# A change to a kernel

A Trainium2 kernel in Tile. Each change is traced through the code before it is run; then its result is given, and at the end why.

## The inputs

From the reference program:

~~~python
D_MODEL = 2048
BATCH = 1
SEQ = 256
DEPTH = 2
N_EVEN = (DEPTH + 1) // 2
N_ODD = DEPTH // 2
N_MEM = 256
ROPE_THETA = 500000.0
ROT_FRAC = 4
EPS = 1e-6
Q_BLOCK = 128
MLA_HEADS = 8
MLA_Q_RANK = 512
MLA_KV_RANK = 256
MLA_NOPE = 128
MLA_ROPE = 64
MLA_V = 128
MOBA_HEADS = 8
MOBA_DH = 128
MOBA_BLOCK = 256
MOBA_TOPK = 3
MOBA_QCHUNK = 32
SWA_HEADS = 16
SWA_KV_HEADS = 2
SWA_DH = 64
SWA_WINDOW = 128
DIL_HEADS = 6
DIL_DH = 128
DIL_PATTERNS = ((128, 1), (512, 4), (2048, 16))
MEM_HEADS = 4
MEM_DH = 128
MEMQ_W = MEM_HEADS * MEM_DH
EVEN_VW = MLA_HEADS * MLA_V + MOBA_HEADS * MOBA_DH + MEMQ_W
EVEN_SPLITS = (MLA_Q_RANK, MLA_KV_RANK, MLA_ROPE, 3 * MOBA_HEADS * MOBA_DH, MEMQ_W, EVEN_VW)
EVEN_IN = sum(EVEN_SPLITS)
ODD_VW = SWA_HEADS * SWA_DH + DIL_HEADS * DIL_DH + MEMQ_W
ODD_SPLITS = ((SWA_HEADS + 2 * SWA_KV_HEADS) * SWA_DH, 3 * DIL_HEADS * DIL_DH, MEMQ_W, ODD_VW)
ODD_IN = sum(ODD_SPLITS)
GRID_W = 64
CTX_LEN = 256
N_MIXERS = 2
N_LRU = (DEPTH + 1) // 2
def setup_inputs(seed=0):
    out = dict(first_inputs(seed))
    for name, value in second_inputs(seed + 1).items():
        if name != "x":
            out[name + "_2"] = value
    return out
def setup_inputs(seed=0):
    import zlib
    import numpy as np
    out = dict(_drawn_inputs(seed))
    spreads = {}
    factors = {'ev_norm_g': 8.0,
     'ev_q_norm_g': 8.0,
     'ev_kv_norm_g': 8.0,
     'ev_mem_norm_g': 8.0,
     'od_norm_g': 8.0,
     'od_sinks': 33.362,
     'od_mem_norm_g': 8.0,
     'final_norm_g': 2.807,
     'lru_conv_b_2': 3.117,
     'lru_gate_b_2': 25.695,
     'att_q_norm_2': 8.0,
     'att_k_norm_2': 8.0,
     'att_lambda_2': 6.981,
     'att_subln_2': 4.822}
    for name, (base, spread) in spreads.items():
        noise = np.random.default_rng([zlib.crc32(name.encode()), seed]).standard_normal(out[name].shape)
        drawn = base * np.exp(spread * noise) if base else spread * noise
        out[name] = __import__('jax').numpy.asarray(drawn.astype(out[name].dtype))
    for name, factor in factors.items():
        out[name] = (out[name] * factor).astype(out[name].dtype)
    return out
~~~

## The kernel

This version passes the check below. Parts that the changes do not touch are left out, as marked.

~~~python
import math
import numpy as np
import concourse.bass as bass
import concourse.tile as tile
from concourse import mybir
F32 = mybir.dt.float32
F32R = mybir.dt.float32r
BF16 = mybir.dt.bfloat16
I32 = mybir.dt.int32
AF = mybir.ActivationFunctionType
ALU = mybir.AluOpType
AX = mybir.AxisListType
P = 128
T = 256
D = 2048
KT = 16
EPS = 1e-6
RAW, MRAW, LATER, AHEAD, AHEAD2 = 4, 2, 0, 1000, 1000
FILL = [2, 2, 2, 1, 2, 2, 2, 1, 1, 2, 3]
HB = 8
SWAP16 = [(i + 16) % 32 for i in range(32)]
SWAP8 = [i + 8 if i < 8 else i - 8 if i < 16 else i for i in range(32)]
# ... lines 23 to 29 stand in the diff
for _name, _w in _VEC:
    _VOFF[_name] = (_n, _n + _w)
    _n += _w
NVEC = _n
class Stream:
# ... lines 35 to 38 left out
    def block(self, i):
        c, j = divmod(i, self.per)
        if c != self.cur:
            self.h, self.l = self.k.load_split(self.ap[c], self.pool)
            self.cur = c
        s = slice(j * self.width, (j + 1) * self.width)
        return self.h[:, s], self.l[:, s]
class Kern:
# ... lines 47 to 49 left out
    def load_split(self, src, pool=None):
        nc = self.nc
        n = src.shape[1]
        raw = self.wp.tile([P, n], F32, tag="raw", bufs=RAW, name="raw")
        nc.sync.dma_start(raw, src)
        if pool is None:
            h = self.wp.tile([P, n], F32R, tag="wh", bufs=3, name="wh")
            l = self.wp.tile([P, n], F32R, tag="wl", bufs=3, name="wl")
        else:
            h, l = (pool.tile([P, n], F32R, tag=t, bufs=1, name=t) for t in ("gh", "gl"))
        with self.tc.high_priority(offset=AHEAD):
            nc.scalar.activation(h, raw, AF.Copy)
            nc.vector.tensor_sub(l, raw, h.bitcast(F32))
        return h, l
    def ps(self, tag, shape=(P, 512)):
        bufs = {"A": 4, "S": 2, "B": 2}[tag]
        return self.pp.tile(list(shape), F32, tag=tag, bufs=bufs, name="ps" + tag)
    def vec(self, name, i=None, n=1):
        o, e = _VOFF[name]
        return self.vecs[:, o:e] if i is None else self.vecs[:, o + i:o + i + n]
# ... lines 70 to 73 left out
    def big(self, shape, name):
        return self.yp.tile(list(shape), F32, tag="y", bufs=16, name=name)
# ... lines 76 to 80 left out
    def proj(self, st, u, acts, n=T):
        p = self.ps("A")
        kt = len(acts)
        for k in range(kt):
            wh, wl = st.block(u * kt + k)
            xh, xl = acts[k]
            self.mm3(p[:, 0:n], wh, wl, xh, xl, k == 0, k == kt - 1)
        return p
    def proj_tok(self, st, g, acts, width, ready=None):
        ps = [self.ps("A"), self.ps("A")]
        kt = len(acts) or KT
        for k in range(kt):
            if ready is not None:
                ready(k)
            wh, wl = st.block(g * kt + k)
            xh, xl = acts[k]
            for t in range(2):
                s = slice(t * P, (t + 1) * P)
                self.mm3(ps[t][:, 0:width], xh[:, s], xl[:, s], wh, wl, k == 0, k == kt - 1)
        return ps
    def scaled_split(self, x2, gcols):
# ... lines 102 to 104 left out
        for i in range(2):
            nc.scalar.activation(h[:, i], x2[:, i], AF.Copy, scale=gcols[i])
            nc.vector.scalar_tensor_tensor(l[:, i], x2[:, i], gcols[i], hf[:, i], ALU.mult, ALU.subtract)
        return [(h[:, i], l[:, i]) for i in range(2)]
    def plain_split(self, y2):
        nc = self.nc
        h, l = self.act_pair()
        nc.scalar.activation(h, y2, AF.Copy)
        nc.vector.tensor_sub(l, y2, h.bitcast(F32))
        return [(h[:, i], l[:, i]) for i in range(2)]
    def sq_acc(self, acc, x, first, scale=1.0):
# ... lines 116 to 119 left out
            s = self.gp.tile([P, T], F32, tag="sq", bufs=2, name="sq")
            nc.scalar.activation(s, x, AF.Square, scale=scale)
            nc.vector.tensor_add(acc, acc, s)
    def sq_last(self, x, scale=1.0):
        s = self.gp.tile([P, T], F32, tag="sq", bufs=2, name="sq")
        self.nc.scalar.activation(s, x, AF.Square, scale=scale)
# ... lines 126 to 128 left out
    def rsqrt(self, y, v, w):
        nc = self.nc
        with self.tc.high_priority(offset=AHEAD2):
            nc.vector.tensor_scalar(y.bitcast(I32), v.bitcast(I32), 1, 0x7FFFFFFF, ALU.logical_shift_right, ALU.bitwise_xor)
            nc.vector.tensor_scalar_mul(y, y, 2.0 ** -65 / 1.4735)
            for _ in range(3):
                nc.vector.tensor_mul(w, y, y)
                nc.vector.scalar_tensor_tensor(w, w, -0.5, v, ALU.mult, ALU.mult)
                nc.vector.scalar_tensor_tensor(y, w, 1.5, y, ALU.add, ALU.mult)
    def col_sums(self, out, accs):
        for t in range(2):
            for i, acc in enumerate(accs):
                self.nc.tensor.matmul(out[:, t:t + 1], acc[:, t * P:(t + 1) * P], self.ones[:, 0:1],
                                      start=i == 0, stop=i == len(accs) - 1)
    def spread(self, out, col):
        self.nc.tensor.transpose(out, col.broadcast_to([P, P]), self.ident)
    def small(self):
        return self.gp.tile([P, 3, 12], F32, tag="small", bufs=4, name="small")
    def rstd(self, accs, n, pool, tag, bufs):
        nc = self.nc
        p = self.ps("S")
        self.col_sums(p, accs)
        r = pool.tile([P, T + 2], F32, tag=tag, bufs=bufs, name="rstd")
        sm = self.small()
# ... lines 153 to 159 left out
    def rope(self, out, p, c, s, rows, mask, tmp):
        nc = self.nc
        nc.vector.tensor_mul(out, p, c)
        nc.vector.stream_shuffle(tmp[0:rows], p[0:rows], mask)
        nc.vector.tensor_mul(tmp[0:rows], tmp[0:rows], s[0:rows])
        nc.vector.tensor_add(out[0:rows], out[0:rows], tmp[0:rows])
# ... lines 166 to 176 left out
    def mod_steps(self):
        nc = self.nc
        for i in range(2):
            for lo, hi in ((0, 16), (16, 24)):
                rs = 1 if i and lo else 2
                for q in range(4):
                    cb = self.gp.tile([P, 2, 512], F32, tag="cb", bufs=1, name="cb")
                    nc.sync.dma_start(cb, self.crow[q].unsqueeze(0).broadcast_to([P, 2, 512]))
                    for pair in range(lo, hi):
                        raw = self.wp.tile([P, 2, 512], F32, tag="mraw", bufs=MRAW, name="mraw")
                        nc.sync.dma_start(raw, self.a["mod_w"][i, q, pair])
                        with self.tc.high_priority(offset=-LATER):
                            for o in range(2):
                                for r in range(rs):
                                    junk = self.gp.tile([P, 512], BF16, tag="junk", bufs=1, name="junk")
                                    nc.vector.scalar_tensor_tensor(
                                        junk, raw[:, o], 1.0, cb[:, r], ALU.mult, ALU.mult,
                                        accum_out=self.part[:, 2 * pair + o, r, q:q + 1])
# ... lines 195 to 200 left out
    def fill(self, n):
        self.due += n
        while self.done + 1 <= self.due + 1e-6:
            self.done += 1
            next(self.filler, None)
    def fill_to(self, n):
        self.due = max(self.due, n)
        self.fill(0)
    def softmax_cols(self, S, P_, cuts, scale, tp, sink=None, mult=None):
        nc = self.nc
        st = tp.tile([P, 8], F32, tag="st", bufs=4, name="st")
# ... lines 212 to 215 left out
        for t, (c0, c1) in enumerate(cuts):
            nc.scalar.activation(P_[:, c0:c1], S[:, c0:c1], AF.Exp, bias=nb[:, t:t + 1], scale=scale,
                                 accum_out=None if mult is not None else l[:, t:t + 1])
# ... lines 219 to 233 left out
        for qt, (c0, c1) in enumerate(self.CAUSAL):
# ... lines 235 to 237 left out
    def pt_causal(self, P_, tp):
# ... lines 239 to 242 left out
        pt = tp.tile([P, 512], F32, tag="pt", bufs=2, name="pt")
# ... lines 244 to 255 left out
        nc.scalar.activation(th, g, AF.Tanh, scale=0.5)
# ... lines 257 to 259 left out
        self.ys = [self.big([P, 2, T], f"y{j}") for j in range(n)]
    def y_put(self, u, o, sg):
        self.nc.vector.scalar_tensor_tensor(self.ys[u // 2][:, u % 2], o, 0.5, sg, ALU.mult, ALU.mult)
    def mem_kv(self, name, stk, stv, tp, rb):
        nc = self.nc
        acc = self.new_acc()
        acts = []
        def ready(k):
# ... lines 268 to 270 left out
                raw = self.wp.tile([P, HB * 128], F32, tag="raw", bufs=RAW, name="raw")
# ... lines 272 to 280 left out
        ps = self.proj_tok(stv, 0, acts, 512, ready)
# ... lines 282 to 288 left out
    def mem_head(self, h, q, km, vm, tp):
        nc = self.nc
        S = self.ps("S")
        for t in range(2):
            nc.tensor.matmul(S[:, t * T:(t + 1) * T], q[:, t * P:(t + 1) * P], km[h // 2][:, h % 2], start=True, stop=True)
        P_ = tp.tile([P, 512], F32, tag="P", bufs=2, name="Pm")
        self.softmax_cols(S, P_, ((0, T), (T, 2 * T)), 128 ** -0.5, tp)
        t_ = self.ps("B")
        for kt in range(2):
# ... lines 298 to 300 left out
        pt = tp.tile([P, 512], F32, tag="pt", bufs=2, name="ptm")
        nc.scalar.activation(pt, t_, AF.Copy)
        o = self.ps("B")
        for kt in range(2):
# ... lines 305 to 308 left out
        acts = []
# ... lines 310 to 319 left out
    def layer0(self):
        nc, tc = self.nc, self.tc
        S = lambda n, w=128: Stream(self, self.a[n], w)
        with tc.tile_pool(name="t0", bufs=2) as tp:
# ... lines 324 to 331 left out
            tabs = tp.tile([P, 4, T], F32, tag="tabs", bufs=1, name="tabs")
# ... lines 333 to 343 left out
            st = S("ev_a")
# ... lines 345 to 361 left out
            kpe, kp, tmp = (tp.tile([P, T], F32, tag=t, bufs=b, name=t) for t, b in (("kpe", 1), ("tmp", 2), ("tmp", 2)))
# ... lines 363 to 366 left out
            stv = S("ev_vb", 512)
# ... lines 368 to 392 left out
            for h in range(8):
                qk = []
                for i in range(2):
# ... lines 396 to 398 left out
                    tmp = tp.tile([P, T], F32, tag="tmp", bufs=2, name="tmp")
                    self.rope(t, p[:, 0:T], tabs[:, 0], tabs[:, 1], 32, SWAP16, tmp)
                    qk.append(t)
                Sp = self.ps("S")
                self.scores_causal(Sp, [qk], mask)
                P_ = tp.tile([P, 512], F32, tag="P", bufs=2, name="P")
                self.softmax_cols(Sp, P_, self.CAUSAL, 128 ** -0.5, tp)
                pt = self.pt_causal(P_, tp)
# ... lines 407 to 412 left out
            stk, stv, stq = S("ev_uk"), S("ev_uv", 512), S("ev_uq")
# ... lines 414 to 418 left out
            for h in range(8):
                if h % 2 == 0:
                    qr = tp.tile([P, T], F32, tag="qr", bufs=2, name="qr")
                    p = self.proj(stq, h // 2 * 3, aq)
                    tmp = tp.tile([P, T], F32, tag="tmp", bufs=2, name="tmp")
# ... lines 424 to 430 left out
                Sp = self.ps("S")
                s = slice(64 * (h % 2), 64 * (h % 2) + 64)
                self.scores_causal(Sp, [(qn, kn), (qr[s], kpe[s])], mask)
                P_ = tp.tile([P, 512], F32, tag="P", bufs=2, name="P")
                self.softmax_cols(Sp, P_, self.CAUSAL, 192 ** -0.5, tp)
                pt = self.pt_causal(P_, tp)
# ... lines 437 to 447 left out
    def layer1(self, acts, acc):
        nc, tc = self.nc, self.tc
        S = lambda n, w=128: Stream(self, self.a[n], w)
        with tc.tile_pool(name="t1", bufs=2) as tp:
# ... lines 452 to 455 left out
            mult = tp.tile([P, 384], F32, tag="mult", bufs=1, name="mult")
# ... lines 457 to 459 left out
            tabs = rt
            for i in range(4):
                nc.vector.tensor_mul(tabs[:, i], rt[:, i], R)
            st = S("od_a")
# ... lines 464 to 467 left out
            tmp = tp.tile([P, T], F32, tag="tmp", bufs=2, name="tmp")
# ... lines 469 to 479 left out
                raw = self.wp.tile([P, HB * 128], F32, tag="raw", bufs=RAW, name="raw")
# ... lines 481 to 503 left out
            for pr in range(8):
# ... lines 505 to 507 left out
                tmp = tp.tile([P, T], F32, tag="tmp", bufs=2, name="tmp")
                self.rope(q, p[:, 0:T], tabs[:, 2], tabs[:, 3], P, SWAP8, tmp)
                pts = []
                for i in range(2):
                    s = slice(64 * i, 64 * i + 64)
                    Sp = self.ps("S")
                    self.scores_causal(Sp, [(q[s], kc[s])], masks[:, 0])
                    P_ = tp.tile([P, 512], F32, tag="P", bufs=2, name="P")
# ... lines 516 to 524 left out
            for h in range(6):
                qk = []
                for i in range(2):
# ... lines 528 to 530 left out
                    tmp = tp.tile([P, T], F32, tag="tmp", bufs=2, name="tmp")
                    self.rope(t, p[:, 0:T], tabs[:, 0], tabs[:, 1], 32, SWAP16, tmp)
                    qk.append(t)
                Sp = self.ps("S")
                self.scores_causal(Sp, [qk], masks[:, 1])
                P_ = tp.tile([P, 512], F32, tag="P", bufs=2, name="P")
                self.softmax_cols(Sp, P_, self.CAUSAL, 128 ** -0.5, tp, mult=mult)
                pt = self.pt_causal(P_, tp)
# ... lines 539 to 574 left out
    def lru(self, yacts):
        nc, tc = self.nc, self.tc
        S = lambda n, w=128: Stream(self, self.a[n], w)
        acts2 = [self.act_pair() for _ in range(KT)]
        with tc.tile_pool(name="t2", bufs=2) as tp:
# ... lines 580 to 593 left out
            p = self.ps("S")
            self.col_sums(p[:, 0:2], [accx, last[0]])
            self.col_sums(p[:, 2:4], [accg, last[1]])
            sm = self.small()
# ... lines 598 to 602 left out
            p = self.ps("S")
            for i in range(4):
                self.spread(p[:, i * P:(i + 1) * P], y[:, i:i + 1])
            r0, r = self.new_acc(), tp.tile([P, T], F32, tag="T", bufs=7, name="r")
# ... lines 607 to 614 left out
            flat = lambda h: h.rearrange("p a t -> p (a t)")
# ... lines 616 to 618 left out
            nc.vector.tensor_scalar_mul(gb, self.vec("gate_b"), 0.5)
            st, sg_ = S("lru_a"), Stream(self, self.a["lru_g"], 128, tp)
            cw = self.vec("conv_w")
            hs = {}
            first = [self.ps("A"), self.ps("A")]
            blocks = [st.block(i) for i in range(2 * KT)]
            for half in range(2):
                for i in range(2):
                    for k in range(KT):
                        h, l = acts2[k]
                        wh, wl = blocks[i * KT + k]
# ... lines 630 to 632 left out
            def chan(j):
# ... lines 634 to 654 left out
                for d in range(2):
                    ts = []
                    for g in range(2):
                        pg = self.ps("SB"[d])
                        wh, wl = sg_.block(4 * j + 2 * d + g)
                        self.mm3(pg, wh, wl, xh, xl, True, True)
                        t_ = tp.tile([P, 512], F32, tag="T", bufs=7, name="T")
# ... lines 662 to 665 left out
                    m = tp.tile([P, 512], F32, tag="T", bufs=7, name="m")
                    e = tp.tile([P, 512], F32, tag="T", bufs=7, name="e")
                    c4, c8 = (cf[:, z, d * KT + j:d * KT + j + 1] for z in range(2))
                    nc.scalar.activation(m, tr, AF.Tanh, scale=c4, bias=c4)
                    nc.scalar.activation(e, tr, AF.Exp, scale=c4, bias=c4)
                    nc.scalar.activation(tr, tr, AF.Exp, scale=c8, bias=c8)
                    nc.vector.scalar_tensor_tensor(tr, tr, 1.0, m, ALU.add, ALU.mult)
                    nc.scalar.activation(tr, tr, AF.Sqrt, scale=-0.25)
                    nc.vector.scalar_tensor_tensor(ti, ti, 1.0, xc, ALU.add, ALU.mult)
                    nc.vector.tensor_mul(ti, ti, tr)
                    if d == 0:
                        nc.vector.tensor_tensor_scan(h, e, ti, 0.0, ALU.mult, ALU.add)
                    else:
                        for a in range(2):
                            rv = lambda z: z[:, a * T:(a + 1) * T][:, ::-1]
                            nc.vector.tensor_tensor_scan(rv(m), rv(e), rv(ti), 0.0 if a == 0 else m[:, 0:1],
                                                         ALU.mult, ALU.add)
                        nc.vector.tensor_add(h, h, m)
            def gate(j):
                nonlocal u
                p = self.proj(st, u, acts, 512)
                u += 1
                th = tp.tile([P, 512], F32, tag="T", bufs=7, name="th")
                nc.scalar.activation(th, p, AF.Tanh, scale=0.5)
                nc.vector.scalar_tensor_tensor(th, th, 1.0, p, ALU.add, ALU.mult)
                nc.vector.scalar_tensor_tensor(hs[j], hs[j], 0.5, th, ALU.mult, ALU.mult)
            for kind, j in LRU_ORDER:
                chan(j) if kind == "u" else gate(j)
                if kind == "g":
                    nc.vector.scalar_tensor_tensor(xk(j), xk(j), gf[:, j:j + 1], r0, ALU.mult, ALU.mult)
                self.fill(FILL[8])
            yacts = []
            for j in range(KT):
                h, l = (flat(z) for z in self.act_pair())
                nc.scalar.activation(h, hs[j], AF.Copy)
                nc.vector.tensor_sub(l, hs[j], h.bitcast(F32))
                yacts.append((h, l))
        return yacts
    def lru_coef(self, tp):
        nc = self.nc
        lam = self.vec("lam")
        cf = self.cp.tile([P, 2, 32], F32, name="cf")
        w = tp.tile([P, 4, 32], F32, tag="T", bufs=7, name="cfw")
        a, s, s2, r = (w[:, i] for i in range(4))
        nc.scalar.activation(a, lam, AF.Abs)
        nc.scalar.activation(a, a, AF.Exp, scale=-1.0)
# ... lines 712 to 720 left out
        nc.vector.tensor_scalar(a, lam, -1.0, 0.0, ALU.mult, ALU.max)
        nc.vector.scalar_tensor_tensor(r, r, 2.0, a, ALU.mult, ALU.add)
# ... lines 723 to 725 left out
    def diff(self, cx, accx, accc):
        nc, tc = self.nc, self.tc
        S = lambda n, w=128: Stream(self, self.a[n], w)
        lam_init = 0.8 - 0.6 * math.exp(-0.3)
        acts2 = [self.act_pair() for _ in range(KT)]
        with tc.tile_pool(name="t3", bufs=2) as tp:
            g2 = self.vec("n2_g", 16, 16)
            p = self.ps("S")
            self.col_sums(p[:, 0:2], accx)
            self.col_sums(p[:, 2:4], accc)
            sm = self.small()
            v, w, y = (sm[:, i, 0:4] for i in range(3))
            nc.vector.tensor_scalar(v, p[:, 0:4], 1.0 / D, EPS, ALU.mult, ALU.add)
            self.rsqrt(y, v, w)
            p = self.ps("S")
            for i in range(4):
                self.spread(p[:, i * P:(i + 1) * P], y[:, i:i + 1])
            r = tp.tile([P, 2 * T], F32, tag="R", bufs=1, name="r")
            nc.scalar.activation(r, p, AF.Copy)
            self.fill_to(161)
            Al, Bl = self.mod_cols(1, 0, g2)
            Ac, Bc = self.mod_cols(1, 1, g2)
            for k in range(KT):
                self.mod_prep(acts2, 0, [k], lambda k: self.xs[k // 2][:, k % 2], r[:, 0:T], Al, Bl, tp, "e", 4)
                self.mod_prep(acts2, 1, [k], lambda k: cx[k // 2][:, k % 2], r[:, T:2 * T], Ac, Bc, tp, "e", 4)
            res = self.dp.tile([P, 8, 2 * T], F32, name="res")
            for j in range(8):
                nc.sync.dma_start(res[:, j], flat_(self.xs[j]))
# ... lines 754 to 763 stand in the diff
            nl = self.cp.tile([P, 4], F32, name="nl")
            nc.vector.tensor_mul(w[:, 0], lv[:, 0:64], lv[:, 64:128])
            nc.vector.tensor_mul(w[:, 1], lv[:, 128:192], lv[:, 192:256])
            nc.vector.tensor_reduce(nl[:, 0:2], w, AX.X, ALU.add)
            nc.scalar.activation(nl[:, 0:2], nl[:, 0:2], AF.Exp)
            nc.vector.tensor_sub(nl[:, 2:3], nl[:, 1:2], nl[:, 0:1])
            nc.vector.tensor_scalar_add(nl[:, 2:3], nl[:, 2:3], -lam_init)
# ... lines 771 to 839 stand in the diff
                    Sc = [self.ps("S"), self.ps("S")]
                    for c in range(2):
# ... lines 842 to 854 stand in the diff
                    nc.vector.tensor_mul(sm[:, 5:6], sm[:, 5:6], neglam)
                    nc.vector.tensor_scalar_mul(es[1], es[1], sm[:, 5:6])
                    nc.vector.scalar_tensor_tensor(es[0], es[0], sm[:, 4:5], es[1], ALU.mult, ALU.add)
                    t_ = self.ps("B")
                    for kt in range(4):
                        s = slice(kt * P, (kt + 1) * P)
                        nc.tensor.transpose(t_[:, s], es[0][:, s], self.ident)
# ... lines 862 to 882 stand in the diff
                u += 1
                th = tp.tile([P, T], F32, tag="th", bufs=1, name="th")
# ... lines 885 to 902 stand in the diff
            for j in range(8):
                self.xs[j] = self.xp.tile([P, 2, T], F32, tag="x", bufs=8, name="x")
                nc.sync.dma_start(flat_(self.xs[j]), res[:, j])
        return yacts
    def main(self):
        nc, tc = self.nc, self.tc
        S = lambda n, w=128: Stream(self, self.a[n], w)
        cp = self.cp
        self.ident = cp.tile([P, P], F32, name="ident")
        self.identb = cp.tile([P, P], BF16, name="identb")
        self.halves = cp.tile([P, P], F32, name="halves")
# ... lines 914 to 921 left out
        acc, acts = self.new_acc(), []
        def each0(u, x):
            self.sq_acc(acc, x, u == 0)
            if u % 2:
                acts.extend(self.scaled_split(self.xs[u // 2], [self.vec("od_g", u - 1), self.vec("od_g", u)]))
# ... lines 927 to 931 left out
        self.fill_to(97)
        cx = self.load_ctx()
        accx, accc = self.new_acc(), self.new_acc()
        st = S("lru_wo")
        for u in range(KT):
            p = self.proj(st, u, yacts, 512)
            x, c = self.xs[u // 2][:, u % 2], cx[u // 2][:, u % 2]
            nc.vector.scalar_tensor_tensor(x, p[:, T:512], self.mod_gate(0, 0, u), x, ALU.mult, ALU.add)
            nc.vector.scalar_tensor_tensor(c, p[:, 0:T], self.mod_gate(0, 1, u), c, ALU.mult, ALU.add)
            if u < KT - 1:
                self.sq_acc(accx, x, u == 0)
                self.sq_acc(accc, c, u == 0)
                self.fill(FILL[9])
            else:
                accx, accc = [accx, self.sq_last(x)], [accc, self.sq_last(c)]
# ... lines 947 to 953 stand in the diff
            x = self.xs[u // 2][:, u % 2]
            nc.vector.scalar_tensor_tensor(x, p[:, 0:T], self.mod_gate(1, 0, u), x, ALU.mult, ALU.add)
            nc.sync.dma_start(self.out[u], x)
    def dump_x(self):
        for u in range(KT):
# ... lines 959 to 966 stand in the diff
        LRU_ORDER.append(("u", _j + 2))
    LRU_ORDER.append(("g", _j))
def body(tc, a, out, dump=None):
    k = Kern(tc, a, out)
    k.dump = dump
    with tc.tile_pool(name="cp", bufs=1) as cp, \
            tc.tile_pool(name="wp", bufs=4) as wp, \
            tc.tile_pool(name="ap", bufs=16) as ap, \
            tc.tile_pool(name="yp", bufs=16) as yp, \
            tc.tile_pool(name="xp", bufs=8) as xp, \
            tc.tile_pool(name="gp", bufs=2) as gp, \
            tc.tile_pool(name="dp", bufs=1, space=bass.MemoryType.DRAM) as dp, \
            tc.tile_pool(name="pp", bufs=2, space=bass.MemoryType.PSUM) as pp:
        k.cp, k.wp, k.ap_, k.yp, k.xp, k.gp, k.dp, k.pp = cp, wp, ap, yp, xp, gp, dp, pp
        k.main()
def _units(w, cols=None):
    if cols is not None:
        w = w[:, cols]
    k, n = w.shape
    b = w.reshape(k // P, P, n // P, P).transpose(2, 0, 1, 3).reshape(-1, HB, P, P)
    return np.ascontiguousarray(b.transpose(0, 2, 1, 3)).reshape(-1, P, HB * P)
def _wide(w, width):
    k, n = w.shape
    per = HB * P // width
    b = w.reshape(k // P, P, n // width, width).transpose(2, 0, 1, 3).reshape(-1, per, P, width)
    return np.ascontiguousarray(b.transpose(0, 2, 1, 3)).reshape(-1, P, per * width)
def _feat(x):
    t, f = x.shape
    return np.ascontiguousarray(x.T.reshape(f // P, P, t).transpose(1, 0, 2)).reshape(P, -1)
def _cols(v):
    v = np.asarray(v)
    return v.reshape(-1, v.shape[-1] // P, P).transpose(2, 0, 1).reshape(P, -1)
def _rng(*spans):
    return np.concatenate([np.arange(a, b) for a, b in spans])
def _rope_tables():
    f32 = np.float32
    t = np.arange(T, dtype=f32)
    def ang(rot):
        inv = f32(1.0) / (f32(500000.0) ** (np.arange(0, rot, 2, dtype=f32) / f32(rot)))
        return (t[None, :] * inv.astype(f32)[:, None]).astype(f32)
    def fill(rows):
        c, s = np.ones((P, T), f32), np.zeros((P, T), f32)
        for p, (a, sign) in rows.items():
            c[p], s[p] = np.cos(a), sign * np.sin(a)
        return c, s
    a = ang(32)
    r128 = fill({**{i: (a[i], -1) for i in range(16)}, **{16 + i: (a[i], 1) for i in range(16)}})
    a = ang(64)
    rows = {}
    for h in range(2):
        for i in range(32):
            rows[64 * h + 32 * (i // 16) + i % 16] = (a[i], -1)
            rows[64 * h + 32 * (i // 16) + 16 + i % 16] = (a[i], 1)
    rmla = fill(rows)
    a = ang(16)
    rows = {}
    for h in range(2):
        for i in range(8):
            rows[64 * h + i] = (a[i], -1)
            rows[64 * h + 8 + i] = (a[i], 1)
# ... lines 1027 to 1042 stand in the diff
    d = q - k
    def lay(m):
        return np.concatenate([m[0:P, 0:P], m[P:T, 0:T]], 1)
    n = ((d >= 0) & (d <= 128)).astype(np.float32) + ((d >= 0) & (d % 4 == 0)) + ((d >= 0) & (d % 16 == 0))
    neg = lambda ok: np.where(lay(ok), 0.0, -1e30).astype(ml_dtypes.bfloat16)
    causal, swa, dil = neg(d >= 0), neg((d >= 0) & (d < 128)), neg(n > 0)
    return causal, np.ascontiguousarray(np.stack([swa, dil], 1)), lay(n).astype(np.float32)
def _layout(x):
    import ml_dtypes
    a = {}
    g = lambda n: np.asarray(x[n])
    a["x"], a["mem"], a["ctx"] = _feat(g("x")[0]), _feat(g("mem")[0]), _feat(g("ctx_2")[0])
    a["ident"] = np.eye(P, dtype=np.float32)
    a["identb"] = np.eye(P).astype(ml_dtypes.bfloat16)
# ... lines 1057 to 1064 stand in the diff
        "ev_mem_g": _cols(g("ev_mem_norm_g")), "ev_g": _cols(g("ev_norm_g")), "q_g": _cols(g("ev_q_norm_g")),
        "kv_g": _cols(g("ev_kv_norm_g")), "od_mem_g": _cols(g("od_mem_norm_g")), "od_g": _cols(g("od_norm_g")),
        "fin_g": _cols(g("final_norm_g")[None]), "n2_g": _cols(g("norm_g_2")),
# ... lines 1068 to 1076 stand in the diff
    pe = _rng((0, 16), (32, 48), (16, 32), (48, 64))
    cols = [_rng((0, 768)), 768 + pe, 768 + pe]
    gates = [4416 + 2048 + P * h for h in range(4)] + [4416 + 1024 + P * h for h in range(8)] + \
        [4416 + P * h for h in range(8)]
    units = []
    pend = None
    for i in range(20):
        if i < 4:
            units.append(3904 + P * i)
        elif i < 12:
            units += [832 + P * (i - 4), 832 + 1024 + P * (i - 4)]
        if pend is not None:
            units.append(gates[pend])
        pend = i
    units.append(gates[pend])
    cols += [np.arange(c, c + P) for c in units]
    a["ev_a"] = _units(w, np.concatenate(cols))
    a["ev_vb"] = _wide(w[:, 832 + 2048:832 + 3072], 512)
    wu = g("ev_w_uq")[0]
    cols = []
    for pr in range(4):
        h0, h1 = 192 * 2 * pr, 192 * (2 * pr + 1)
        cols += [h0 + 128 + pe, h1 + 128 + pe, np.arange(h0, h0 + P), np.arange(h1, h1 + P)]
    a["ev_uq"] = _units(wu, np.concatenate(cols))
    wk = g("ev_w_ukv")[0]
    a["ev_uk"] = _units(wk, _rng(*[(256 * h, 256 * h + P) for h in range(8)]))
    a["ev_uv"] = _wide(wk[:, _rng(*[(256 * h + P, 256 * h + 256) for h in range(8)])], 512)
    for n in ("ev", "od"):
        wm = g(n + "_w_mem_kv")[0]
        a[n + "_mem_k"], a[n + "_mem_v"] = _units(wm[:, 0:512]), _wide(wm[:, 512:1024], 512)
    a["ev_wo"] = _units(g("ev_w_out")[0][np.concatenate([np.arange(c - 4416, c - 4416 + P) for c in gates])])
    w = g("od_w_in")[0]
    pair = lambda p, o: _rng((o + 64 * p, o + 64 * p + 64), (o + 64 * (p + 8), o + 64 * (p + 8) + 64))
    span = lambda a, b: [np.arange(c, c + P) for c in range(a, b, P)]
    gates = span(4096 + 1792, 6400) + [pair(p, 4096) for p in range(8)] + span(4096 + 1024, 4096 + 1792)
    cols = [np.arange(1024, 1152)]
    pend = None
    for i in range(18):
        if i < 4:
            c = 3584 + P * i
            cols.append(np.arange(c, c + P))
        elif i < 12:
            cols.append(pair(i - 4, 0))
        else:
            c = 1280 + P * (i - 12)
            cols += [np.arange(c, c + P), np.arange(c + 768, c + 768 + P)]
        if pend is not None:
            cols.append(gates[pend])
        pend = i
    cols.append(gates[pend])
    a["od_a"] = _units(w, np.concatenate(cols))
    wv = w[:, _rng((1152, 1280), (1280 + 1536, 1280 + 2304))]
    a["od_v0"], a["od_v1"] = _wide(wv[:, 0:512], 512), _wide(wv[:, 512:896], 384)
    a["od_wo"] = _units(g("od_w_out")[0][np.concatenate(gates) - 4096])
    w = g("lru_w_in_2")[0]
    a["lru_a"] = _units(w, np.concatenate([np.arange(P) + P * j + (0 if kd == "u" else D) for kd, j in LRU_ORDER]))
    gw = g("lru_gate_w_2")[0].transpose(2, 3, 0, 1, 4)
# ... lines 1134 to 1143 stand in the diff
    w = g("mod_w_2").transpose(0, 2, 1).reshape(2, 24, 2, P, 4, 512)
    a["mod_w"] = np.ascontiguousarray(w.transpose(0, 4, 1, 3, 2, 5))
    return a
def kernel(**inputs):
# ... lines 1148 to 1153 left out
    out = nc.dram_tensor("out_0_dram", (KT, P, T), F32, kind="ExternalOutput").ap()
# ... lines 1155 to 1158 left out
    return np.ascontiguousarray(y.reshape(D, T).T).reshape(1, T, D)
~~~

## The check

Each version is built for the chip and then run in the instruction-level simulator with its race detector on. The run must end, and the outputs must be finite and agree with the reference within bounds. A version can fail by a data race, a semaphore race, a deadlock, NaN or inf, wrong values, a read of memory that it has not written, or a refusal by the build. The simulator fills memory that was never written with NaN and refuses most reads of bytes that still belong to an earlier tile. Tile gives a tile its slot at its first write; tiles of one tag take their slots in the order in which the code first writes them, while other ready work may be reordered; a deadlock over slots is found when the kernel is built.

## Change 1, to the kernel above

~~~diff
--- before.py
+++ after.py
@@ -23,7 +23,7 @@
 _VEC = [
     ("ev_mem_g", 16), ("ev_g", 16), ("q_g", 4), ("kv_g", 2), ("od_mem_g", 16), ("od_g", 16),
     ("fin_g", 16), ("n2_g", 32), ("mod_b", 96), ("conv_w", 64), ("conv_b", 16),
-    ("gate_b", 64), ("lam", 32), ("att_qg", 1), ("att_kg", 1), ("att_qgs", 1), ("att_kgs", 1), ("subln", 1),
+    ("gate_b", 64), ("lam", 32), ("subln", 1),
     ("sinks", 16),
 ]
 _VOFF, _n = {}, 0
@@ -754,10 +754,12 @@
             flat = lambda h: h.rearrange("p a t -> p (a t)")
             acts = [(flat(h), flat(l)) for h, l in acts2]
             lat = [(h[:, 0], l[:, 0]) for h, l in acts2]
-            tb = tp.tile([P, 4, T], F32, tag="tb", bufs=1, name="tb")
+            tb = tp.tile([P, 4, 2, 64], F32, tag="tb", bufs=1, name="tb")
             nc.sync.dma_start(tb, self.a["rope2"])
-            for i, n in enumerate(("att_qg", "att_qgs", "att_kg", "att_kgs")):
-                nc.vector.tensor_scalar_mul(tb[:, i], tb[:, i], self.vec(n))
+            gq = tp.tile([P, 4, 64], F32, tag="gq", bufs=1, name="gq")
+            nc.sync.dma_start(gq, self.a["gains"])
+            nc.vector.tensor_mul(tb, tb, gq.unsqueeze(2).broadcast_to([P, 4, 2, 64]))
+            kg = gq[:, 2]
             lv = tp.tile([P, 256], F32, tag="e", bufs=4, name="lv")
             nc.sync.dma_start(lv, self.a["lamv"])
             w = tp.tile([P, 2, 64], F32, tag="e", bufs=4, name="lamw")
@@ -771,69 +773,77 @@
             neglam = nl[:, 2:3]
             nc.vector.tensor_scalar_mul(nl[:, 3:4], self.vec("subln"), 1.0 - lam_init)
             gsub = nl[:, 3:4]
-            st, stv = S("att_a"), S("att_v", 256)
+            st, stq, stk, stv = S("att_g"), S("att_q", 256), S("att_k", 256), S("att_v", 256)
             u = 0
             self.y_pairs(8)
             half = lambda c: slice(64 * c, 64 * c + 64)
-            def values(h):
-                ps = [self.ps("A"), self.ps("A")]
+            def tokens(sw, j, n):
+                ps = [self.ps("A") for _ in range(n)]
                 for k in range(KT):
-                    wh, wl = stv.block(h // 2 * KT + k)
+                    wh, wl = sw.block(j * KT + k)
                     xh, xl = acts[k]
-                    for t in range(4):
+                    for t in range(2 * n):
                         s = slice(t * P, (t + 1) * P)
                         o = ps[t // 2][:, t % 2 * T:(t % 2 + 1) * T]
                         self.mm3(o, xh[:, s], xl[:, s], wh, wl, k == 0 and t % 2 == 0, k == KT - 1 and t % 2 == 1)
+                return ps
+            def values(j):
                 vt = [self.big([P, 2, T], f"v{i}") for i in range(2)]
-                for i in range(2):
-                    nc.scalar.activation(flat(vt[i]), ps[i], AF.Copy)
+                for v, p in zip(vt, tokens(stv, j, 2)):
+                    nc.scalar.activation(flat(v), p, AF.Copy)
                 return vt
-            def queries_keys():
-                nonlocal u
-                p = self.proj(st, u, lat)
-                q = tp.tile([P, T], F32, tag="q", bufs=1, name="q")
-                tmp = tp.tile([P, T], F32, tag="tmp", bufs=2, name="tmp")
-                sq = tp.tile([P, T], F32, tag="sqq", bufs=1, name="sqq")
-                nc.scalar.activation(sq, p[:, 0:T], AF.Square)
-                self.rope(q, p[:, 0:T], tb[:, 0], tb[:, 1], P, SWAP16, tmp)
+            comps = lambda z: z.rearrange("p (t c f) -> p t c f", t=2, f=64)
+            def normed(ps, tabs):
+                rr = tp.tile([P, 3, 16], F32, tag="rr", bufs=2, name="rr")
+                n = 8 * len(ps)
+                v, w, y = (rr[:, i, 0:n] for i in range(3))
+                zs = []
+                for i, (p, tab) in enumerate(zip(ps, tabs)):
+                    z = self.big([P, 512], "z")
+                    nc.scalar.activation(z, p, AF.Square)
+                    nc.vector.tensor_reduce(v[:, 8 * i:8 * i + 8], z.rearrange("p (c f) -> p c f", f=64), AX.X, ALU.add)
+                    z4, p4 = comps(z), comps(p)
+                    if tab is None:
+                        nc.vector.tensor_mul(z4, p4, kg.unsqueeze(1).unsqueeze(1).broadcast_to([P, 2, 4, 64]))
+                    else:
+                        c, s = (tb[:, tab + a].unsqueeze(2) for a in range(2))
+                        nc.vector.tensor_mul(z4, p4, c.broadcast_to([P, 2, 4, 64]))
+                        tmp = tp.tile([P, 512], F32, tag="tmp", bufs=1, name="tmp")
+                        t4 = comps(tmp)
+                        for a, b in ((0, 32), (32, 0)):
+                            nc.vector.tensor_mul(t4[:, :, :, a:a + 32], p4[:, :, :, b:b + 32],
+                                                 s[:, :, :, a:a + 32].broadcast_to([P, 2, 4, 32]))
+                        nc.vector.tensor_add(z, z, tmp)
+                    zs.append(z)
+                nc.vector.tensor_scalar(v, v, 1.0 / 64, EPS, ALU.mult, ALU.add)
+                self.rsqrt(y, v, w)
+                for i, z in enumerate(zs):
+                    z3 = z.rearrange("p (c f) -> p c f", f=64)
+                    nc.vector.tensor_mul(z3, z3, y[:, 8 * i:8 * i + 8].unsqueeze(2).broadcast_to([P, 8, 64]))
+                return zs
+            def turned(zs, h):
+                p = self.ps("S")
+                for t in range(2 * len(zs)):
+                    z = zs[t // 2][:, t % 2 * T + h * P:t % 2 * T + (h + 1) * P]
+                    nc.tensor.transpose(p[:, t * P:(t + 1) * P], z, self.ident)
+                return p
+            def prepare(h, zq, zk):
+                p = turned(zq, h % 2)
                 qs = self.xp.tile([P, 2, T], F32R, tag="x", bufs=8, name="qs")
                 for c in range(2):
-                    nc.scalar.activation(qs[half(c), c], q[half(c)], AF.Copy)
-                    nc.vector.tensor_sub(qs[half(1 - c), c], q[half(c)], qs[half(c), c].bitcast(F32))
-                p = self.proj(st, u + 1, acts, 512)
-                u += 2
-                sk = tp.tile([P, 512], F32, tag="sqk", bufs=1, name="sqk")
-                nc.scalar.activation(sk, p, AF.Square)
-                kk = tp.tile([P, 512], F32, tag="kk", bufs=1, name="kk")
-                tmp = tp.tile([P, T], F32, tag="tmp", bufs=2, name="tmp")
-                nc.scalar.activation(kk[:, T:512], p[:, T:512], AF.Copy, scale=self.vec("att_kg"))
-                self.rope(kk[:, 0:T], p[:, 0:T], tb[:, 2], tb[:, 3], P, SWAP16, tmp)
-                pc = self.ps("S")
-                for t in range(6):
-                    z = sq[:, t * P:(t + 1) * P] if t < 2 else sk[:, (t - 2) * P:(t - 1) * P]
-                    nc.tensor.matmul(pc[:, 2 * t:2 * t + 2], z, self.halves[:, 0:P:64], start=True, stop=True)
-                rr = tp.tile([P, 3, 12], F32, tag="rr", bufs=3, name="rr")
-                v, w, y = (rr[:, i] for i in range(3))
-                nc.vector.tensor_scalar(v, pc[:, 0:12], 1.0 / 64, EPS, ALU.mult, ALU.add)
-                self.rsqrt(y, v, w)
-                wide = tp.tile([P, 4, 2, 64], F32, tag="e", bufs=4, name="wide")
-                nc.scalar.activation(wide, y[:, 4:12].rearrange("p (t c) -> p t c", c=2).unsqueeze(3).broadcast_to([P, 4, 2, 64]),
-                                     AF.Copy)
-                pk = self.ps("S")
-                for t in range(4):
-                    nc.tensor.transpose(pk[:, t * P:(t + 1) * P], wide[:, t].rearrange("p c f -> p (c f)"), self.ident)
-                nc.vector.tensor_mul(kk, kk, pk)
+                    nc.scalar.activation(qs[half(c), c], p[half(c), 0:T], AF.Copy)
+                    nc.vector.tensor_sub(qs[half(1 - c), c], p[half(c), 0:T], qs[half(c), c].bitcast(F32))
+                p = turned(zk, h % 2)
+                kh = tp.tile([P, 512], F32R, tag="e", bufs=4, name="kh")
+                kl = self.xp.tile([P, 512], F32R, tag="x", bufs=8, name="kl")
+                nc.scalar.activation(kh, p, AF.Copy)
+                nc.vector.tensor_sub(kl, p, kh.bitcast(F32))
                 ks = [self.xp.tile([P, 512], F32R, tag="x", bufs=8, name=f"ks{c}") for c in range(2)]
-                kl = self.xp.tile([P, 512], F32R, tag="x", bufs=8, name="kl")
-                kh = tp.tile([P, 512], F32R, tag="e", bufs=4, name="kh")
-                nc.scalar.activation(kh, kk, AF.Copy)
-                nc.vector.tensor_sub(kl, kk, kh.bitcast(F32))
                 for c in range(2):
                     for i in range(2):
-                        nc.scalar.activation(ks[c][half(i)], kk[half(c)], AF.Copy)
-                return (qs, y), (ks, kl)
-            def attend(h, vt, q, k):
-                (qs, rq), (ks, kl) = q, k
+                        nc.scalar.activation(ks[c][half(i)], kh[half(c)].bitcast(F32), AF.Copy)
+                return qs, ks, kl
+            def attend(h, vt, qs, ks, kl):
                 o = self.ps("B")
                 for qt in range(2):
                     t = slice(qt * P, (qt + 1) * P)
@@ -842,13 +852,11 @@
                         nc.tensor.matmul(Sc[c], qs[:, c, t], ks[c], start=True, stop=False)
                         nc.tensor.matmul(Sc[c], qs[half(c), c, t], kl[half(c)], start=False, stop=True)
                     sm = tp.tile([P, 8], F32, tag="sm", bufs=3, name="sm")
-                    rr = rq[:, 2 * qt:2 * qt + 2]
                     es = []
                     for c in range(2):
                         nc.vector.tensor_reduce(sm[:, c:c + 1], Sc[c], AX.X, ALU.max, negate=True)
-                        nc.vector.tensor_mul(sm[:, c:c + 1], sm[:, c:c + 1], rr[:, c:c + 1])
                         e = tp.tile([P, 512], F32, tag="e", bufs=4, name="e")
-                        nc.scalar.activation(e, Sc[c], AF.Exp, scale=rr[:, c:c + 1], bias=sm[:, c:c + 1],
+                        nc.scalar.activation(e, Sc[c], AF.Exp, bias=sm[:, c:c + 1],
                                              accum_out=sm[:, 2 + c:3 + c])
                         es.append(e)
                     nc.vector.reciprocal(sm[:, 4:6], sm[:, 2:4])
@@ -862,21 +870,21 @@
                     pt = tp.tile([P, 512], F32, tag="pt", bufs=2, name="pt")
                     nc.scalar.activation(pt, t_, AF.Copy)
                     for kt in range(4):
-                        nc.tensor.matmul(o[:, t], vt[kt // 2][:, kt % 2, h % 2 * P:(h % 2 + 1) * P],
-                                         pt[:, kt * P:(kt + 1) * P], start=kt == 0, stop=kt == 3)
-                on = self.ys[h // 2][:, h % 2]
-                nc.scalar.activation(on, o[:, 0:T], AF.Copy)
-                so = tp.tile([P, T], F32, tag="so", bufs=1, name="so")
-                nc.scalar.activation(so, o[:, 0:T], AF.Square)
-                po = self.ps("S")
-                self.col_sums(po, [so])
+                        nc.tensor.matmul(o[:, t], pt[:, kt * P:(kt + 1) * P],
+                                         vt[kt // 2][:, kt % 2, h % 2 * P:(h % 2 + 1) * P], start=kt == 0, stop=kt == 3)
                 sm = self.small()
                 v, w, y = (sm[:, i, 0:2] for i in range(3))
-                nc.vector.tensor_scalar(v, po[:, 0:2], 1.0 / P, EPS, ALU.mult, ALU.add)
+                on = tp.tile([P, T], F32, tag="on", bufs=2, name="on")
+                for qt in range(2):
+                    t = slice(qt * P, (qt + 1) * P)
+                    nc.scalar.activation(on[:, t], o[:, t], AF.Square, accum_out=v[:, qt:qt + 1])
+                nc.vector.tensor_scalar(v, v, 1.0 / P, EPS, ALU.mult, ALU.add)
                 self.rsqrt(y, v, w)
-                for t in range(2):
-                    self.spread(po[:, T + t * P:T + (t + 1) * P], y[:, t:t + 1])
-                nc.vector.scalar_tensor_tensor(on, on, gsub, po[:, T:2 * T], ALU.mult, ALU.mult)
+                for qt in range(2):
+                    t = slice(qt * P, (qt + 1) * P)
+                    nc.scalar.activation(on[:, t], o[:, t], AF.Copy, scale=y[:, qt:qt + 1])
+                    nc.tensor.transpose(o[:, T + qt * P:T + (qt + 1) * P], on[:, t], self.ident)
+                nc.scalar.activation(self.ys[h // 2][:, h % 2], o[:, T:2 * T], AF.Copy, scale=gsub)
             def gate(h):
                 nonlocal u
                 p = self.proj(st, u, lat)
@@ -885,18 +893,25 @@
                 nc.scalar.activation(th, p[:, 0:T], AF.Tanh, scale=0.5)
                 nc.vector.scalar_tensor_tensor(th, th, 1.0, p[:, 0:T], ALU.add, ALU.mult)
                 self.y_put(h, self.ys[h // 2][:, h % 2], th)
-            vt = {}
-            for i in range(17):
-                if i < 16:
-                    if i % 2 == 0:
-                        vt[i // 2] = values(i)
-                    new = queries_keys()
-                if i >= 1:
-                    attend(i - 1, vt[(i - 1) // 2], *nxt)
+            vts, ready = {}, {}
+            for i in range(18):
+                j = i // 2
+                if i % 2 == 0:
+                    if j < 8:
+                        vts[j] = values(j)
+                        zq = normed(tokens(stq, j, 1), (0,))
+                    if j > 0:
+                        ready[i - 1] = prepare(i - 1, *zs)
+                elif j < 8:
+                    zs = zq, normed(tokens(stk, j, 2), (2, None))
+                if i >= 2:
+                    attend(i - 2, vts[j - 1], *ready[i - 2])
                     self.fill(FILL[10])
+                if i % 2 and j < 8:
+                    ready[i - 1] = prepare(i - 1, *zs)
                 for h in GATES.get(i, ()):
                     gate(h)
-                nxt = new
+            self.fill_to(193)
             yacts = []
             for j in range(8):
                 yacts += self.plain_split(self.ys[j])
@@ -947,7 +962,6 @@
         if self.dump == 2:
             return self.dump_x()
         yacts = self.diff(cx, accx, accc)
-        self.fill_to(193)
         st = S("att_wo")
         for u in range(KT):
             p = self.proj(st, u, yacts)
@@ -959,8 +973,8 @@
             self.nc.sync.dma_start(self.out[u], self.xs[u // 2][:, u % 2])
 def flat_(h):
     return h.rearrange("p a t -> p (a t)")
-GATES = {i: [i - 4] for i in range(4, 16)}
-GATES[16] = [12, 13, 14, 15]
+GATES = {i: [i - 6] for i in range(6, 16)}
+GATES.update({16: [10, 11, 12], 17: [13, 14, 15]})
 LRU_ORDER = [("u", 0), ("u", 1)]
 for _j in range(16):
     if _j + 2 < 16:
@@ -1027,16 +1041,11 @@
     rswa = fill(rows)
     inv = (f32(10000.0) ** (-np.arange(16, dtype=f32) / f32(16))).astype(f32)
     rc = [np.repeat(np.arange(T // 64), 64).astype(f32), np.tile(np.arange(64), T // 64).astype(f32)]
-    rows = {}
-    for c in range(2):
-        for ax in range(2):
-            for f in range(16):
-                an = (rc[ax] * inv[f]).astype(f32)
-                rows[c * 64 + ax * 32 + f] = (an, -1)
-                rows[c * 64 + ax * 32 + 16 + f] = (an, 1)
-    ax = fill(rows)
+    an = np.concatenate([r[:, None] * inv for r in rc], 1).astype(f32)
+    c, s = (np.concatenate([z, y], 1).reshape(2, P, 64).transpose(1, 0, 2)
+            for z, y in ((np.cos(an), np.cos(an)), (-np.sin(an), np.sin(an))))
     st = lambda *z: np.ascontiguousarray(np.stack(z, 1)).astype(f32)
-    return (st(*r128, *rmla), st(*r128, *rswa), st(ax[0] * f32(0.125), ax[1] * f32(0.125), *ax))
+    return (st(*r128, *rmla), st(*r128, *rswa), st(c * f32(0.125), s * f32(0.125), c, s))
 def _masks():
     import ml_dtypes
     q, k = np.arange(T)[:, None], np.arange(T)[None, :]
@@ -1057,8 +1066,6 @@
     a["halves"] = np.kron(np.eye(2), np.ones((64, 64))).astype(np.float32)
     a["rope0"], a["rope1"], a["rope2"] = _rope_tables()
     a["mask_causal"], a["mask1"], a["mult"] = _masks()
-    sw = np.concatenate([np.arange(32 * b, 32 * b + 32)[SWAP16] for b in range(2)])
-    two = lambda v: np.concatenate([v, v])[:, None]
     qg, kg = g("att_q_norm_2")[0], g("att_k_norm_2")[0]
     rep = lambda v: np.broadcast_to(v.reshape(1, -1), (P, v.size))
     parts = {
@@ -1068,9 +1075,12 @@
         "mod_b": _cols(g("mod_b_2")),
         "conv_w": _cols(g("lru_conv_w_2")[0]), "conv_b": _cols(g("lru_conv_b_2")),
         "gate_b": g("lru_gate_b_2")[0].transpose(3, 0, 1, 2).reshape(P, -1), "lam": _cols(g("lru_lambda_2")[0]),
-        "att_qg": two(qg), "att_kg": two(kg), "att_qgs": two(qg[sw]), "att_kgs": two(kg[sw]),
         "subln": g("att_subln_2")[0][:, None], "sinks": rep(g("od_sinks")[0]),
     }
+    turn = np.arange(64).reshape(2, 2, 16).transpose(1, 0, 2).reshape(-1)
+    qg, kg = qg[turn], kg[turn]
+    a["gains"] = np.ascontiguousarray(np.broadcast_to(
+        np.stack([qg, np.roll(qg, 32), kg, np.roll(kg, 32)]), (P, 4, 64)))
     a["lamv"] = np.ascontiguousarray(rep(g("att_lambda_2")[0]))
     a["vecs"] = np.ascontiguousarray(np.concatenate([parts[n] for n, _ in _VEC], 1))
     w = g("ev_w_in")[0]
@@ -1134,10 +1144,9 @@
     a["lru_g"] = np.ascontiguousarray(gw).reshape(-1, P, 4 * P)
     a["lru_wo"] = _units(g("lru_w_out_2")[0])
     w = g("att_w_in_2")[0]
-    starts = []
-    for i in range(17):
-        starts += ([P * i, D + P * i] if i < 16 else []) + [3 * D + P * h for h in GATES.get(i, ())]
-    a["att_a"] = _units(w, np.concatenate([np.arange(c, c + P) for c in starts]))
+    cols = (np.arange(32)[:, None] * 64 + turn).reshape(-1)
+    a["att_q"], a["att_k"] = _wide(w[:, cols], 256), _wide(w[:, D + cols], 256)
+    a["att_g"] = _units(w[:, 3 * D:])
     a["att_v"] = _wide(w[:, 2 * D:3 * D], 256)
     a["att_wo"] = _units(g("att_w_out_2")[0])
     a["crow"] = np.concatenate([g("c_2"), g("c_ctx_2")[None]], 0)
~~~

### Trace

1. Hunks in order.
 - `_VEC` drops four gain columns.
 - `tb` becomes [P,4,2,64]. New `gq` [P,4,64] comes from `a["gains"]`; `kg = gq[:, 2]`.
 - Streams become `att_g`, `att_q`, `att_k`, `att_v`. `tokens`, `normed`, `turned` and `prepare` replace `queries_keys`. Tags touched: A, S, y (new `z`), x, e, rr, tmp.
 - `attend` loses the query scale on Exp.
 - The value product swaps operands. Its norm moves to token rows, with transposes into `o[:, T:2T]`; new tag `on`.
 - The loop runs 18 trips; `fill_to(193)` moves inside `diff`; GATES shifts.
 - Host side: new rope tables, `turn`, `gains`, weight layouts.

2. Are host permutation and tables consistent? `turn` reshapes 64 as (axis 2, half 2, f 16) and puts half first, so new position 32·half+16·axis+f holds old 32·axis+16·half+f. Rotation partners, formerly 16 apart, are now 32 apart. `an` is [256,32] with column 16·axis+f. The cosine is doubled and the sine is (-sin, +sin), giving [256,64], laid out [P,2,64]. Stacking four on axis 1 gives [P,4,2,64], the shape of `tb`. Old signs were -1 for the first half and +1 for the second; these match.

3. Is the gain on the sine term the partner's? `np.roll(qg, 32)[a]` is qg[(a-32) mod 64], the partner. `gains` row order (q, rolled q, k, rolled k) matches tables (c/8, s/8, c, s), and `tb[:, i, t, f] *= gq[:, i, f]`. `kg` is row 2, the plain key gain, used for context tokens. `gq` is written by DMA before both reads. The four removed vector names have no printed reader left.

4. Weight order: `_wide(w[:, cols], 256)` puts column group outer and k inner, so `sw.block(j * KT + k)` is right. Here `per` is 4, and 16 blocks make four whole chunks. No stream therefore holds a half-used `wh` across another's loads, and three buffers are enough. `att_g` has 16 blocks per unit at 8 per chunk, also whole. GATES gives 0 to 9 at trips 6 to 15, then 10,11,12, then 13,14,15: 16 units in order, agreeing with `u`.

5. `tokens` flags: with n=1, t=0 at k=0 starts the bank, and t=1 has no start. The Trainium skill's PSUM page says a first matmul clears the bits of the whole 2 KiB bank, so the first unflagged write to the other columns overwrites. Only one start occurs per bank, and later k accumulates in both halves. Tokens 0 to 255 are latent and 256 to 511 context, as `mod_prep` wrote them into `acts2`.

6. `normed` by hand: p is [128,512], two token tiles by four components by 64. Square goes to `z`, and the reduce writes 8 columns of `v`, all n columns covered for n=8 or 16. `z4` then overwrites `z` after that reduce, a dependency that Tile tracks. For a=0, `tmp` columns 0..31 take p columns 32..63, and for a=32 the reverse, so all of `tmp` is written before the add. Operands have three free dimensions and one PSUM input each; the second is SBUF at the same start partition. The final multiply uses y column t·4+c, the same order as "(c f)". Query carries 0.125, gain and rstd, so Exp without scale is consistent.

7. `prepare`: `turned(zq, h % 2)` fills columns 0..255 of one S bank and `turned(zk, ...)` all 512. The head slice is at t%2·256 + h%2·128, and the transposed rows are two components of 64. For c=0, `qs[0:64,0]` is the high part and `qs[64:128,0]` the residue; c=1 mirrors, so every byte that `Sc` reads is written. The residue subtraction reads PSUM and SBUF both from half(c). `ks` comes from `kh`, already rounded, so its value equals the former rounding; `kl` is p minus `kh`.

8. Does tag x overrun? Each prepare first-writes four tiles (qs, kl, ks0, ks1). On even trip i, ready[i-2] plus ready[i-1] make 8 of 8. Odd trip i attends i-2, freeing four, before prepare(i-1). Trip 2: prepare(1) beside ready[0]; trip 9: attend(7), then prepare(8); trip 16: prepare(15) beside ready[14]. The old `xs` copies are already sent to `res`, so their slots return.

9. Does tag y deadlock at 16 slots? Trip 14: v6 and v7 take 4, z of j=6 takes 3, new zq takes 1, finished `ys` pairs 0..5 take 6: 14. After prepare(13) frees three, attend(12) adds pair 6: 12. Trip 15 adds two z: 14. Trip 16 has v7 2, z 3 and ys 8: 13. Earlier trips hold fewer pairs. Whatever tag `cx` uses, its last read precedes this loop. No first write waits on a later reader.

10. Tag e: `kh` dies within prepare and `es` takes two per query tile, within 4. B: `o` plus one `t_` is two; the second `t_` follows the evacuation into `pt`. S: at most two are needed together. A: two per `tokens` and one for a gate, within 4.

11. Value product: `pt` slice is [keys, queries], the stationary operand; the moving operand is [keys, 128 dims]. So `o[:, t]` is [queries, dims], complete per query tile before the next start. Square with `accum_out` fills both columns of `v`; v/128 plus EPS goes through `rsqrt`. Copy with a per-row scale feeds a transpose into `o[:, 256:512]`, columns unused until then, and those start flags clear only bits, not the data still read. `gsub` is per dimension, which is the partition after the transpose. Same-bank traffic between PE and ACT is inside one tile, so Tile orders it.

12. Loop: head 15 is attended on trip 17 before gates 13 to 15. `zs` keeps the previous pair until prepare(i-1) on even trips, even though `zq` was rebound. `vts[j-1]` for h=i-2 is the right pair on both parities. Fill is called 16 times as before, and `fill_to(193)` still precedes the `mod_gate(1, 0, u)` reads.

13. Space shrinks: `tb` loses 2 KiB, q, sqq and so 1 KiB each, sqk and kk 2 KiB each; gq adds 1 KiB and `on` 2 KiB. `kernel` input binding is left out, so how it binds `gains` is unseen.

14. Nothing found fails. The riskiest access is the eight-slot x tag on even trips, closed by `attend(i - 2, ...)` standing ahead of the odd-trip prepare. The forecast is a pass, with residual doubt on builder acceptance of the multi-dimensional broadcasts.

Verdict before the run: it passes the check (chance of passing: 86 in 100).

### Result

The version passed the check.

## Why change 1 passed

A near version deadlocked:

~~~text
DeadlockException: Deadlock detected!
Tile qs_19977 (needed by I-19978, InstActivation from kernel.py::837) is waiting for a slot of tag 'x' of pool 'xp' (bufs=8); all of that tag's slots are held by kl_19585, kl_19600, ks0_19588, ks0_19603, ks1_19589, ks1_19604, qs_19321, qs_19329.
Tile psS_19991 (needed by I-19993, InstMatmult from kernel.py::862) is waiting for a slot of tag 'S' of pool 'pp' (bufs=2); all of that tag's slots are held by psS_19974, psS_19982.
Tile z_21155 (needed by I-21156, InstActivation from kernel.py::803) is waiting for a slot of tag 'kk' of pool 't3' (bufs=3); all of that tag's slots are held by z_20305, z_20313, z_20801.
[cut]
~~~

From that version to this one:

~~~diff
--- before.py
+++ after.py
@@ -800,5 +800,5 @@
                 zs = []
                 for i, (p, tab) in enumerate(zip(ps, tabs)):
-                    z = tp.tile([P, 512], F32, tag="kk", bufs=3, name="z")
+                    z = self.big([P, 512], "z")
                     nc.scalar.activation(z, p, AF.Square)
                     nc.vector.tensor_reduce(v[:, 8 * i:8 * i + 8], z.rearrange("p (c f) -> p c f", f=64), AX.X, ALU.add)
@@ -828,30 +828,20 @@
                     nc.tensor.transpose(p[:, t * P:(t + 1) * P], z, self.ident)
                 return p
-            def queries(j):
-                zs = normed(tokens(stq, j, 1), (0,))
-                qs = []
-                for h in range(2):
-                    p = turned(zs, h)
-                    q = self.xp.tile([P, 2, T], F32R, tag="x", bufs=8, name="qs")
-                    for c in range(2):
-                        nc.scalar.activation(q[half(c), c], p[half(c), 0:T], AF.Copy)
-                        nc.vector.tensor_sub(q[half(1 - c), c], p[half(c), 0:T], q[half(c), c].bitcast(F32))
-                    qs.append(q)
-                return qs
-            def keys(j):
-                zs = normed(tokens(stk, j, 2), (2, None))
-                out = []
-                for h in range(2):
-                    p = turned(zs, h)
-                    kh = tp.tile([P, 512], F32R, tag="e", bufs=4, name="kh")
-                    kl = self.xp.tile([P, 512], F32R, tag="x", bufs=8, name="kl")
-                    nc.scalar.activation(kh, p, AF.Copy)
-                    nc.vector.tensor_sub(kl, p, kh.bitcast(F32))
-                    ks = [self.xp.tile([P, 512], F32R, tag="x", bufs=8, name=f"ks{c}") for c in range(2)]
-                    for c in range(2):
-                        for i in range(2):
-                            nc.scalar.activation(ks[c][half(i)], kh[half(c)].bitcast(F32), AF.Copy)
-                    out.append((ks, kl))
-                return out
+            def prepare(h, zq, zk):
+                p = turned(zq, h % 2)
+                qs = self.xp.tile([P, 2, T], F32R, tag="x", bufs=8, name="qs")
+                for c in range(2):
+                    nc.scalar.activation(qs[half(c), c], p[half(c), 0:T], AF.Copy)
+                    nc.vector.tensor_sub(qs[half(1 - c), c], p[half(c), 0:T], qs[half(c), c].bitcast(F32))
+                p = turned(zk, h % 2)
+                kh = tp.tile([P, 512], F32R, tag="e", bufs=4, name="kh")
+                kl = self.xp.tile([P, 512], F32R, tag="x", bufs=8, name="kl")
+                nc.scalar.activation(kh, p, AF.Copy)
+                nc.vector.tensor_sub(kl, p, kh.bitcast(F32))
+                ks = [self.xp.tile([P, 512], F32R, tag="x", bufs=8, name=f"ks{c}") for c in range(2)]
+                for c in range(2):
+                    for i in range(2):
+                        nc.scalar.activation(ks[c][half(i)], kh[half(c)].bitcast(F32), AF.Copy)
+                return qs, ks, kl
             def attend(h, vt, qs, ks, kl):
                 o = self.ps("B")
@@ -904,19 +894,22 @@
                 nc.vector.scalar_tensor_tensor(th, th, 1.0, p[:, 0:T], ALU.add, ALU.mult)
                 self.y_put(h, self.ys[h // 2][:, h % 2], th)
+            vts, ready = {}, {}
             for i in range(18):
                 j = i // 2
-                if i < 16:
-                    if i % 2 == 0:
-                        vt, qs = values(j), queries(j)
-                    else:
-                        ks = keys(j)
+                if i % 2 == 0:
+                    if j < 8:
+                        vts[j] = values(j)
+                        zq = normed(tokens(stq, j, 1), (0,))
+                    if j > 0:
+                        ready[i - 1] = prepare(i - 1, *zs)
+                elif j < 8:
+                    zs = zq, normed(tokens(stk, j, 2), (2, None))
                 if i >= 2:
-                    h = i % 2
-                    attend(i - 2, pv, pq[h], *pk[h])
+                    attend(i - 2, vts[j - 1], *ready[i - 2])
                     self.fill(FILL[10])
+                if i % 2 and j < 8:
+                    ready[i - 1] = prepare(i - 1, *zs)
                 for h in GATES.get(i, ()):
                     gate(h)
-                if i % 2:
-                    pv, pq, pk = vt, qs, ks
             self.fill_to(193)
             yacts = []
~~~

The tightest place is tag `x` of `xp` with `bufs=8`. A prepared head costs four slots: `qs`, `kl` and two `ks`. The new `prepare(h, zq, zk)` writes one head at a time, always on trip h+1, and `attend` of head h stands on trip h+2. So the writes for head h+2, on trip h+3, always follow the reads of head h. At most two heads, 4 + 4 = 8 slots, are live.

The near version wrote a pair at a time: `queries(j)` two `qs`, `keys(j)` six more, all 8 slots. On the next even trip `qs = values(j), queries(j)` stood ahead of `attend(i - 2, pv, pq[h], *pk[h])`. The message lists exactly that pair as holders: two each of `qs`, `kl`, `ks0` and `ks1`. `qs_19977` waits for a slot that only attending can free. Meanwhile `psS_19974` and `psS_19982`, likely the two `turned` results, fill tag `S`, so `psS_19991`, likely an attend score, cannot start. That closes the cycle. The third waiter, `z` on tag `kk` with three slots, is likely downstream of it. Here `z` uses the 16-slot tag `y`: on an even trip three old `z` plus the new `zq` are live, four in all. Four against three `kk` slots is not run.

The slot-at-first-write rule comes from the stated check; the holders come from the message.

On a chip. No chip run of this version is shown, and a pass in the simulator leaves that open.

The trace in hindsight. The forecast was right. Step 8 decided it: its count of 8 of 8, one head per `prepare`, is the margin that the near version lacked. Step 9's peak of 14 of 16 in tag `y` recounts correctly. Its 13 for trip 16 is one too many: `prepare(15, ...)` reads the three `z` before `attend(14, ...)` writes the eighth `ys` pair, so at most 12 are live there.

Step 14 is false where the risk is "closed by `attend(i - 2, ...)` standing ahead of the odd-trip prepare". With the two swapped on an odd trip, the older head's 4 and the new 4 still make 8. What closes it is that attending head h comes one trip before preparing head h+2.

Step 10's "two per `tokens`" is false for queries: `tokens(stq, j, 1)` takes one.

The pass settles the doubt over the broadcasts and the binding of `gains`, whose lines in `kernel` are left out.

To carry over. When a change prepares operands ahead of use in a pool with a fixed number of slots, count the tiles written per step against those still unread, and where a first write stands ahead of the read that frees its slot, check that this read does not depend on that write or on work that waits behind it. Also check that a waiting writer does not hold the PSUM slots that this read needs.
